# A change to a kernel

A Trainium2 kernel in raw Bass. Each change is traced through the code before it is run; then its result is given, and at the end why.

## The inputs

From the reference program:

~~~python
D_MODEL = 2048
BATCH = 1
SEQ = 256
DEPTH = 2
DEC_BATCH = 1
DEC_SEQ = 64
PAST_LEN = 512
CHUNK = 64
QBLOCK = 128
HEAD_DIM = 64
MIX_WIDTH = D_MODEL
GROUP_WIDTH = MIX_WIDTH // 4
A_HEADS = GROUP_WIDTH // HEAD_DIM
A_KV_HEADS = 2
A_WINDOW = 128
A_WIN_CHUNKS = A_WINDOW // CHUNK
B_HEADS = 4
B_QK_DIM = 64
B_V_DIM = GROUP_WIDTH // B_HEADS
C_HEADS = 8
C_Q_RANK = 384
C_KV_RANK = 128
C_NOPE = 64
C_ROPE = 32
C_V_DIM = GROUP_WIDTH // C_HEADS
ROPE_THETA = 10000.0
D_HEADS = 8
D_HEAD_DIM = GROUP_WIDTH // D_HEADS
D_FF = 4 * D_MODEL
PLE_DIM = 256
NORM_EPS = 1e-6
NEG = -1e30
IN_SPLITS = (A_HEADS * HEAD_DIM, A_KV_HEADS * HEAD_DIM, A_KV_HEADS * HEAD_DIM,
             B_HEADS * 2 * B_QK_DIM, B_HEADS * 2 * B_QK_DIM, B_HEADS * B_V_DIM,
             C_Q_RANK, C_KV_RANK, C_ROPE,
             D_HEADS * D_HEAD_DIM, D_HEADS * D_HEAD_DIM, D_HEADS * D_HEAD_DIM, D_HEADS)
IN_WIDTH = sum(IN_SPLITS)
kernel_name = 'hybrid_stream_encoder_step'
~~~

The reference program's inputs, by name, type and shape:

~~~text
x_prompt: float32 [1, 256, 2048]
x_sample: float32 [1, 64, 2048]
p_prompt: float32 [2, 1, 256, 256]
p_sample: float32 [2, 1, 64, 256]
cache_a_k: float32 [2, 1, 128, 2, 64]
cache_a_v: float32 [2, 1, 128, 2, 64]
cache_b_k: float32 [2, 1, 512, 4, 2, 64]
cache_b_v: float32 [2, 1, 512, 4, 128]
cache_c_kv: float32 [2, 1, 512, 128]
cache_c_krope: float32 [2, 1, 512, 32]
cache_d_k: float32 [2, 1, 512, 8, 64]
cache_d_v: float32 [2, 1, 512, 8, 64]
cache_d_logf: float32 [2, 1, 512, 8]
g_mix: float32 [2, 2048]
w_in: float32 [2, 2048, 4392]
a_gq: float32 [2, 64]
a_gk: float32 [2, 64]
a_sinks: float32 [2, 8]
b_gq: float32 [2, 64]
b_gk: float32 [2, 64]
b_lq1: float32 [2, 64]
b_lk1: float32 [2, 64]
b_lq2: float32 [2, 64]
b_lk2: float32 [2, 64]
b_gout: float32 [2, 128]
c_gcq: float32 [2, 384]
c_wq_up: float32 [2, 384, 768]
c_gckv: float32 [2, 128]
c_wkv_up: float32 [2, 128, 1024]
c_gqn: float32 [2, 64]
c_gkn: float32 [2, 64]
c_gqr: float32 [2, 32]
c_gkr: float32 [2, 32]
d_gq: float32 [2, 64]
d_gk: float32 [2, 64]
d_bf: float32 [2, 8]
w_out: float32 [2, 2048, 2048]
g_mlp: float32 [2, 2048]
w_up: float32 [2, 2048, 8192]
w_down: float32 [2, 8192, 2048]
g_ple: float32 [2, 2048]
w_ple: float32 [2, 256, 2048]
w_ple_gate: float32 [2, 2048, 2048]
~~~

## The kernel

This version passes the check below. Parts that the changes do not touch are left out, as marked.

~~~python
import concourse.bass as bass
from concourse import mybir
from contextlib import ExitStack
DM, SEQ, DSEQ, PAST, DEPTH = 2048, 256, 64, 512, 2
TOK = SEQ + DSEQ
CHUNK, WINDOW = 64, 128
HD = 64
ROPE, CQR, CKVR = 32, 384, 128
FF, PLE = 8192, 256
EPS = 1e-6
NEG = -1e30
KB = DM // 128
UK = 2
XW = 256 + 128
RING = 4
FG = FF // DM
W_A, W_B, W_C, W_D = 0, 768, 2304, 2848
CEXT, DEXT = HD + ROPE, HD + 2
KEYS = PAST + DSEQ
ALLK = KEYS + SEQ
T_ID, T_TRI, T_NDA, T_NDB, T_MC, T_MD, T_NDS, T_COS, T_SIN, T_END = (
# ... lines 22 to 25 left out
VOFF, _n = {}, 0
for _name, _w in VECS:
    VOFF[_name] = _n
    _n += _w
VW = _n
GROUPS = "AABBCCDD"
MAPS = 4
def items_of(group):
    return [((0, 1), 0, 128), ((2, 3), 128, 128)] if group == "B" else [((m,), m * HD, HD) for m in range(MAPS)]
ITEMS = [(j, maps, col, w) for j, g in enumerate(GROUPS) for maps, col, w in items_of(g)]
N_ITEMS = len(ITEMS)
N_MAPS = MAPS * len(GROUPS)
def build(nc, I, O):
# ... lines 39 to 42 left out
    with ctx:
        f32r = mybir.dt.float32r
        top = [nc.sbuf_base + (-nc.sbuf_base) % 64]
        def sb(name, shape, dtype=f32, at=None):
            words = 1
            for n in shape[1:]:
                words *= n
            if at is None:
                at = top[0]
                top[0] += 4 * (words + (-words) % 8)
            return nc.alloc_sbuf_tensor_at(name, shape, dtype, offset=at)
        def sem(name):
            return ctx.enter_context(nc.semaphore(name))
        at = top[0]
        x = sb("x", [128, KB, TOK])
        proj_b = sb("proj_b", [128, 3, 1536], at=at)
        early = top[0]
# ... lines 60 to 62 left out
        xw = sb("xw", [128, KB, XW], f32r, early)
        xv = sb("xv", [128, KB, 256], f32r, early + 4 * KB * XW)
        kext = sb("kext", [128, 7, MAPS, CEXT])
# ... lines 66 to 71 stand in the diff
        at = top[0]
        kT = sb("kT", [128, MAPS, ALLK])
        qT = sb("qT", [128, MAPS, TOK])
        vtok = sb("vtok", [128, 7, 256])
        prob = sb("prob", [128, 4, 960])
        probT = sb("probT", [128, 704])
        xhi = sb("xhi", [128, KB, TOK], f32r, at)
        xlo = sb("xlo", [128, KB, TOK], f32r, at + 4 * KB * TOK)
        assert at + 8 * KB * TOK <= top[0]
# ... lines 81 to 87 stand in the diff
        ones = sb("ones", [128, 128])
        eps = sb("eps", [128, 1])
        at = top[0]
        arena = sb("arena", [128, KB * TOK])
        hlo = sb("hlo", [128, KB, TOK], f32r, at)
        proj_d = arena[:, 0:3 * 1544].rearrange("p (t n) -> p t n", t=3)
        plout = arena[:, :].rearrange("p (b n) -> p b n", b=KB)
        otok = sb("otok", [128, 3, 256])
        otmp = sb("otmp", [128, 3, 256])
        flog = sb("flog", [128, 7, 8])
        fcum = sb("fcum", [128, 7, 8])
        fsm = sb("fsm", [128, 8, 24])
# ... lines 100 to 112 left out
        at = top[0]
        proj_ac = sb("proj_ac", [128, 3, 768], at=at)
# ... lines 115 to 122 left out
        sq = prob[:, :, :].rearrange("p a b -> p (a b)")
        ps = ctx.enter_context(nc.psum_tensor("ps", [128, 8, 512], f32))
        psf = ps[:, :, :].rearrange("p b n -> p (b n)")
        ident = table[:, T_ID:T_ID + 128]
        tri = table[:, T_TRI:T_TRI + 128]
        cos = table[:, T_COS:T_COS + 48].rearrange("p (t n) -> p t n", t=3)
        sin = table[:, T_SIN:T_SIN + 48].rearrange("p (t n) -> p t n", t=3)
        def proj(g):
            return proj_ac if g in "AC" else proj_b if g == "B" else proj_d
        def v(name):
            w = dict(VECS)[name]
            return vec[:, VOFF[name]:VOFF[name] + w]
        raw_loaded = [sem(f"raw_loaded{i}") for i in range(RING)]
        unit_used = sem("unit_used")
# ... lines 137 to 139 left out
        wout_added = sem("wout_added")
# ... lines 141 to 155 left out
        proj_copied = sem("proj_copied")
        sq_ready = sem("sq_ready")
        ssq_ready = sem("ssq_ready")
        root_ready = sem("root_ready")
        group_ready = sem("group_ready")
        prep_full = sem("prep_full")
        prep_copied = [sem("prep_copied_act"), sem("prep_copied_dve")]
        ext_ready = sem("ext_ready")
        lat_full = sem("lat_full")
        lat_copied = [sem("lat_copied_act"), sem("lat_copied_dve")]
        fz_ready = sem("fz_ready")
        fz_act = sem("fz_act")
        flog_ready = sem("flog_ready")
        fcum_full = sem("fcum_full")
# ... lines 170 to 180 left out
        job_out = sem("job_out")
        oT_full = sem("oT_full")
        hid_copied = sem("hid_copied")
        mix_loaded = sem("mix_loaded")
        vec_loaded = sem("vec_loaded")
        kc_loaded = sem("kc_loaded")
        vc_loaded = sem("vc_loaded")
        fc_loaded = sem("fc_loaded")
# ... lines 189 to 205 left out
        UNITS, TAIL0 = 408, 108
# ... lines 207 to 218 left out
        CHUNK_AT = {c[0]: c for cs in WIN.values() for c in cs}
        GROUP_OF = {c[0]: g for g, cs in WIN.items() for c in cs}
        N_WIN = len(CHUNK_AT)
        DONE_A, DONE_B, DONE_D, DONE_C = 2, 5, 9, 11
        FILL = {0: {"prep": 7, "copied": 1, "T0": 9, "T1": 7, "T2": 10, "V2": 1, "T3": 9, "V3": 1, "out": 3},
                1: {"prep": 3, "copied": 1, "T0": 8, "T1": 11, "V1": 1, "T2": 10, "V2": 1, "T3": 9, "V3": 1, "out": 3},
                2: {"prep": 8, "copied": 1, "S0": 3, "T0": 12, "V0": 2, "T1": 10, "out": 8},
                3: {"prep": 10, "copied": 1, "S0": 5, "T0": 12, "T1": 14, "V1": 2, "out": 8}}
# ... lines 227 to 234 stand in the diff
            return [(no, u, t) for no, units, _, _, _ in WIN[g] for u in range(units) for t in range(3)]
        AT, OUT_AT = {}, {}
        STREAM = [(no, u) for no, u, t in pieces("A") if t == 0]
        N_UP = len(STREAM)
        N_WU = sum(c[1] for c in CHUNK_AT.values())
        _todo = pieces("B") + pieces("D") + pieces("C")
        for _j, _places in FILL.items():
# ... lines 242 to 245 left out
        assert not _todo and len(STREAM) == N_WU
        for _round, _jobs in enumerate(((4, 5), (6, 7))):
# ... lines 248 to 255 stand in the diff
                    _n += _w
            assert _n == KB * _parts
        assert len(STREAM) == TAIL0
        POS = {unit: i for i, unit in enumerate(STREAM)}
# ... lines 260 to 265 left out
        USED, _n = {}, N_UP
        for _j in range(len(GROUPS)):
# ... lines 268 to 274 stand in the diff
        KEYS_AT = {j: USED[j - 1, "PREP"] + RING if j else RING for j in range(len(GROUPS))}
# ... lines 276 to 284 left out
        NORM = {n: i for i, n in enumerate(["A", "B", "O2", "O3", "C", "L4", "L5", "D"])}
        N_NORM = len(NORM)
# ... lines 287 to 300 left out
        KEXTENT = {"A": HD, "B": HD, "C": CEXT, "D": DEXT}
# ... lines 302 to 306 left out
            return psf[:, (q % 2) * 1024:(q % 2) * 1024 + 960]
# ... lines 308 to 315 stand in the diff
            return cached_keys(g) + DSEQ
        def kdT(j):
            return kT[0:KEXTENT[GROUPS[j]], :, :]
        def kext_of(g):
            w = KEXTENT[g]
            return kext[:, :, :, :].rearrange("p a b c -> p (a b c)")[:, 0:7 * MAPS * w].rearrange(
                "p (t m c) -> p t m c", t=7, m=MAPS)
        def qext_of(g):
            w = KEXTENT[g]
            return qext[:, :, :, :].rearrange("p a b c -> p (a b c)")[:, 0:3 * MAPS * w].rearrange(
                "p (t m c) -> p t m c", t=3, m=MAPS)
# ... lines 327 to 338 left out
        def cached_key_src(j, m, t):
            g = GROUPS[j]
            return kcache[:, t, m * HD:(m + 1) * HD] if g in "AB" else kext_of(g)[:, t, m, :]
# ... lines 342 to 348 stand in the diff
            if g == "A":
# ... lines 350 to 352 left out
        def _(sp):
            def hold(s, value):
                sp.wait_ge(s, value)
                sp.sem_inc(sp_passed, 1)
            def load(l, q4, u, dst_cols, src, tail=False):
# ... lines 358 to 360 left out
                else:
                    sp.wait_ge(unit_used, l * UNITS + 4 * q4 + u + 1)
# ... lines 363 to 515 left out
            def hold(s, value):
                pool.wait_ge(s, value)
                pool.sem_inc(pool_passed, 1)
# ... lines 519 to 545 left out
        KC = [1, 2, 3, 4, 6, 6, 7, 8]
        VC = [1, 2, 3, 4, 4, 4, 5, 6]
        @block.tensor
        def _(pe):
            mm = nc.tensor.matmul
            def hold(s, value):
                pe.wait_ge(s, value)
                pe.sem_inc(pe_passed, 1)
# ... lines 554 to 618 left out
            def w_out_block(l, r, b, part):
# ... lines 620 to 627 left out
                at = POS[f"out{r}", b // per_unit]
# ... lines 629 to 643 left out
            def prep(l, j):
                g = GROUPS[j] if j != "lat" else None
                for i, (what, m) in enumerate(PREP[j]):
# ... lines 647 to 650 left out
                    if what in ("q", "cq", "kn", "ckvn"):
# ... lines 652 to 659 left out
                        tr(ps[0:w, b, s:s + DSEQ], src(2)[0:DSEQ, :]).then_inc(prep_full, 1)
                    else:
                        for t in range(3 if g == "A" else 0, 4):
# ... lines 663 to 680 stand in the diff
                    else:
                        last.then_inc(unit_used, 3)
# ... lines 683 to 698 stand in the diff
                S, K, km = scores(q), KEXTENT[g], (0 if g == "A" else m)
# ... lines 700 to 731 left out
            def weigh_values(l, it):
                j, maps, col, w = ITEMS[it]
# ... lines 734 to 746 left out
            def attention(l, j):
# ... lines 748 to 756 left out
                for i, it in enumerate(its):
                    following = ITEMS[it + 1][1] if it + 1 in its else ()
                    fill(l, j, f"S{i}")
# ... lines 760 to 765 stand in the diff
                        for m in following:
# ... lines 767 to 786 left out
            for k in range(KB):
# ... lines 788 to 791 left out
                tr(ps[:, k % 8, 256:TOK], arena[0:DSEQ, k * 128:(k + 1) * 128]).then_inc(x_full, 1)
            pe.sem_inc(unit_used, RING)
            with pe.Fori(0, DEPTH) as l:
                hold(half_free, l * CHUNKS + 2)
                for no, u, t in pieces("A"):
                    w_in_piece(l, no, u, t)
                    if (no, u, t) == (0, 7, 2):
                        hold(acc_ready, l * 3 + 1)
                        for tile in range(3):
                            last = mm(ps[:, 3, tile:tile + 1], acc[:, tile * 128:(tile + 1) * 128], ones[:, 0:1],
# ... lines 802 to 831 stand in the diff
                    if g in "AB":
                        hold(kc_loaded, 16 * (l * KC[-1] + KC[j]))
# ... lines 834 to 882 left out
        def norm_views(name):
# ... lines 884 to 889 left out
            if name[0] == "L":
                return [(kext[:, :, :, 0:HD], 7, MAPS, HD, 0), (qext[:, :, :, 0:HD], 3, MAPS, HD, 28),
                        (qext[:, :, :, HD:CEXT], 3, MAPS, ROPE, 40)]
            return [(otok[:, :, :].rearrange("p t (h d) -> p t h d", d=128), 3, 2, 128, 0)]
# ... lines 894 to 900 stand in the diff
            if what == "cq":
                return cqT[:, m * TOK:(m + 1) * TOK], ps[:, b, 0:TOK]
# ... lines 903 to 906 left out
            K = KEXTENT[GROUPS[j]]
# ... lines 908 to 916 left out
        def _(act):
            A = nc.scalar.activation
            def halves(l, units):
                for n in units:
                    s = n % RING
                    _, _, nk, ncol, _ = CHUNK_AT[STREAM[n][0]]
                    act.wait_ge(raw_loaded[s], 16 * (l * SLOT + n // RING + 1))
                    act.wait_ge(unit_used, l * UNITS + n + 1)
                    A(whi[:, s, 0:nk * ncol], ring[:, s, 0:nk * ncol], ACT.Copy).then_inc(hi_ready, 1)
            def gain_pass(l):
                halves(l, (0,))
                act.wait_ge(half_free, l * CHUNKS + 2)
                for b in range(KB):
                    A(xw[:, b, 0:TOK], x[:, b, :], ACT.Copy, scale=gains[:, 0, b:b + 1]).then_inc(gained, 1)
                    if b in (2, 5, 8):
                        halves(l, (b // 3 + 1,))
            def upper_halves(l, n, slots=range(RING)):
                for s in slots:
                    act.wait_ge(raw_loaded[s], 16 * (l * SLOT + n + 1))
                    act.wait_ge(unit_used, l * UNITS + RING * n + s + 1)
                    A(whi[:, s, :], ring[:, s, :], ACT.Copy).then_inc(hi_ready, 1)
# ... lines 938 to 940 left out
                    A(t1[:, b % 2, :], t0[:, b % 2, :], ACT.Sigmoid).then_inc(sig_ready, 1)
# ... lines 942 to 954 stand in the diff
                    spans[w] = (min(lo, o), max(hi, o + t * h))
# ... lines 956 to 961 stand in the diff
                    act.wait_ge(prep_full, l * N_PREP + prep_no(j, i) + 1)
                    dst, src = prep_target(j, what, m, i % 4)
                    A(dst, src, ACT.Copy).then_inc(prep_copied[0], 1)
# ... lines 965 to 979 left out
            def attention(l, j):
                its = [i for i, it in enumerate(ITEMS) if it[0] == j]
                halves(l, HALVES.get((j, "copied"), ()))
                exps(l, j, its[0], ITEMS[its[0]][1])
# ... lines 984 to 989 stand in the diff
                    halves(l, HALVES.get((j, f"T{i}"), ()))
# ... lines 991 to 998 left out
                        exps(l, j, it + 1, following)
# ... lines 1000 to 1005 stand in the diff
                halves(l, HALVES.get((j, "out"), ()))
                if j == len(GROUPS) - 1:
                    upper_halves(l, TAIL0 // RING, (0, 1))
                for fb in range(2):
                    act.wait_ge(oT_full, l * 16 + 2 * j + fb + 1)
                    dst = hhi if GROUPS[j] == "D" else hid
                    A(dst[:, 2 * j + fb, :], ps[:, 4 - fb, 0:TOK], ACT.Copy).then_inc(hid_copied, 1)
            act.wait_ge(cleared, 1)
            with act.Fori(0, DEPTH) as l:
# ... lines 1015 to 1019 left out
                act.wait_ge(proj_copied, l * N_WIN + DONE_A)
                norm(l, "A")
                for j, g in enumerate(GROUPS):
                    if j == 2:
                        act.wait_ge(lam_in, l + 1)
                        A(lam[:, 2:4], lam[:, 0:2], ACT.Exp).then_inc(lam_exp, 1)
                        act.wait_ge(proj_copied, l * N_WIN + DONE_B)
                        norm(l, "B", HALVES[2, "prep"][0:1])
                        halves(l, HALVES[2, "prep"][1:])
                    if j == 4:
# ... lines 1030 to 1055 stand in the diff
                    attention(l, j)
# ... lines 1057 to 1073 left out
        def _(dve):
# ... lines 1075 to 1077 left out
            def done(ins):
                count[0] += 1
                ins.then_inc(step, 1)
                dve.wait_ge(step, here[0] + count[0])
            here = [None]
            def mul(out, a, b):
                return V.tensor_tensor(out, a, b, ALU.mult)
            def add(out, a, b):
                return V.tensor_tensor(out, a, b, ALU.add)
# ... lines 1087 to 1117 left out
            def copy_chunk(l, no):
                _, units, nk, ncol, c0 = CHUNK_AT[no]
# ... lines 1120 to 1124 left out
                for t in range(3):
                    if t < 2:
                        dve.wait_ge(proj_full, l * 2 * N_WIN + 2 * no + t + 1)
                    else:
                        dve.wait_ge(unit_used, l * UNITS + POS[no, units - 1] + 1 + RING)
# ... lines 1130 to 1135 left out
                V.scalar_tensor_tensor(out=dst[0:DSEQ, :], in0=src[DSEQ:128, :], scalar=rtok[0:DSEQ, 2:3], in1=dst[0:DSEQ, :],
                                       op0=ALU.mult, op1=ALU.add).then_inc(proj_copied, 1)
            def filled(l, j, place):
# ... lines 1139 to 1141 left out
                for r, b, part in OUT_AT.get((j, place), []):
# ... lines 1143 to 1146 left out
                    if b % OUT_UNIT[r] < OUT_UNIT[r] - 1:
                        dve.wait_ge(wout_full, l * KB // 2 + b // 2 + 1)
# ... lines 1149 to 1167 stand in the diff
                return proj(g)[:, :, a:b].rearrange("p t (h d) -> p t h d", d=d)
            def rope(x1, x2, c, s, a, b):
                mul(a, x2, s)
                done(mul(b, x1, s))
                mul(x1, x1, c)
# ... lines 1173 to 1178 stand in the diff
                    dve.wait_ge(prep_full, l * N_PREP + prep_no(j, i) + 1)
                    dst, src = prep_target(j, what, m, i % 4)
                    V.tensor_copy(dst, src).then_inc(prep_copied[1], 1)
            def bias_and_max(l, j, maps):
                g, hh = GROUPS[j], j % 2
                for m in maps:
# ... lines 1185 to 1203 left out
                    if g == "A":
                        sink = v("a_sinks")[:, q:q + 1].broadcast_to([128, 3])
                        done(V.tensor_tensor(mx[:, q, :], mx[:, q, :], sink, ALU.max))
                        V.tensor_tensor(es[:, q, :], sink, mx[:, q, :], ALU.subtract).then_inc(sink_ready, 1)
                    V.tensor_scalar(sm[:, q, :], mx[:, q, :], -scale_of(g), None, ALU.mult).then_inc(shift_ready, 1)
            def attention(l, j):
                g, hh = GROUPS[j], j % 2
# ... lines 1211 to 1216 stand in the diff
                    following = ITEMS[it + 1][1] if it + 1 in its else ()
# ... lines 1218 to 1237 left out
                        dve.wait_ge(out_ready, l * N_ITEMS + it)
# ... lines 1239 to 1244 stand in the diff
                    o = ps[:, 4, 0:3 * w].rearrange("p (t d) -> p t d", t=3)
# ... lines 1246 to 1251 left out
                    else:
                        done(last)
                        V.tensor_copy(otmp[:, 0, 0:1], otok[:, 0, 0:1]).then_inc(out_copied, 1)
                    filled(l, j, f"V{i}")
                if g == "B":
                    norm(l, f"O{j}")
                    gain(otok[:, :, :].rearrange("p t (h d) -> p t h d", d=128), v("b_gout"), 3, 2, 128).then_inc(job_out, 1)
                else:
                    V.tensor_copy(otmp[:, 0, 1:2], otok[:, 0, 0:1]).then_inc(job_out, 1)
# ... lines 1261 to 1283 left out
            with dve.Fori(0, DEPTH) as l:
# ... lines 1285 to 1299 left out
                gain(heads("A", 512, 640), v("a_gk"), 3, 2, HD).then_inc(group_ready, 1)
                for j, g in enumerate(GROUPS):
                    if j == 2:
# ... lines 1303 to 1307 left out
                        gain(heads("B", 512, 1024), v("b_gk"), 3, 8, HD).then_inc(group_ready, 1)
                    if j == 4:
# ... lines 1310 to 1314 left out
                        a = otmp[:, 0, 0:48].rearrange("p (t n) -> p t n", t=3)
                        b = otmp[:, 0, 48:96].rearrange("p (t n) -> p t n", t=3)
# ... lines 1317 to 1400 stand in the diff
                    prep(l, j)
# ... lines 1402 to 1405 left out
                dve.wait_ge(stored["D"], 16 * N_STORED["D"] * (l + 1))
# ... lines 1407 to 1417 left out
                with dve.Fori(0, FG) as g:
# ... lines 1419 to 1423 left out
                    for c in range(4):
                        for m in range(4):
                            block_done(l, MLP0 + 64 * g + 8 * c, 4 + 8 * g + c, m)
                            ins = V.scalar_tensor_tensor(out=t0[:, m % 2, :], in0=ps[:, 4 * (c % 2) + m, 0:TOK], scalar=0.0,
# ... lines 1428 to 1508 left out
    for tile, first in enumerate((0, 128, PAST)):
# ... lines 1510 to 1519 left out
    arrays, I, O = {}, {}, {}
# ... lines 1521 to 1523 left out
        I[name] = nc.dram_tensor(f"in_{name}", a.shape, mybir.dt.from_np(a.dtype), kind="ExternalInput").ap()
# ... lines 1525 to 1529 left out
~~~

## The check

Each version is built for the chip and then run in the instruction-level simulator with its race detector on. The run must end, and the outputs must be finite and agree with the reference within bounds. A version can fail by a data race, a semaphore race, a deadlock, NaN or inf, wrong values, a read of memory that it has not written, or a refusal by the build. The simulator fills memory that was never written with NaN and refuses most reads of bytes that still belong to an earlier tile.

## Change 1, to the kernel above

~~~diff
--- before.py
+++ after.py
@@ -66,6 +66,8 @@
         qext = sb("qext", [128, 3, MAPS, CEXT])
         cqT = sb("cqT", [128, 3 * TOK + 64])
         ckvT = sb("ckvT", [128, ALLK])
+        vtok5 = sb("vtok5", [128, 7, 256])
+        assert top[0] <= early + 4 * KB * (XW + 256)
         top[0] = early + 4 * KB * (XW + 256)
         kcache = sb("kcache", [128, 4, 256])
         wlo = sb("wlo", [128, RING, 1024], f32r, top[0] - 4 * RING * 1024)
@@ -81,7 +83,9 @@
         at = top[0]
         ring = sb("ring", [128, RING, 1024])
         rlo = sb("rlo", [128, RING, 1024], f32r, at)
+        at = top[0]
         whi = sb("whi", [128, RING, 1024], f32r)
+        ahead = sb("ahead", [128, 3072], at=at)
         table = sb("table", [128, T_END])
         vec = sb("vec", [128, VW])
         gains = sb("gains", [128, 3, KB])
@@ -227,8 +231,9 @@
         OUT_K = [(0, 8), (8, 12)]
         OUT_PARTS = (2, 1)
         OUT_UNIT = (1, 2)
-        OUT_FILL = {4: {"norm": 4, "lat": 8, "T0": 1, "T1": 1, "T2": 1, "T3": 1},
-                    5: {"lat": 8, "copied": 1, "T0": 2, "T1": 2, "T2": 2, "T3": 1},
+        LAT_AT = {(4, "lat"): 0, (4, "T0"): 1}
+        OUT_FILL = {4: {"norm": 4, "lat": 6, "T0": 2, "T1": 2, "T2": 2, "T3": 2},
+                    5: {"copied": 2, "T0": 3, "T1": 3, "T2": 3, "T3": 3},
                     6: {"norm": 4, "prep": 1, "T0": 1, "T1": 1, "T2": 1, "T3": 1},
                     7: {"prep": 1, "T0": 2, "T1": 2, "T2": 1, "T3": 1}}
         def pieces(g):
@@ -248,8 +253,8 @@
             _n, _parts = 0, OUT_PARTS[_round]
             for _j in _jobs:
                 for _place, _w in OUT_FILL[_j].items():
-                    if _place == "lat":
-                        STREAM += [("lat", 4 * (_j - 4) + i) for i in range(4)]
+                    if (_j, _place) in LAT_AT:
+                        STREAM += [("lat", 4 * LAT_AT[_j, _place] + i) for i in range(4)]
                     OUT_AT[_j, _place] = [(_round, (_n + i) // _parts, (_n + i) % _parts) for i in range(_w)]
                     STREAM += [(f"out{r}", b // OUT_UNIT[r]) for r, b, part in OUT_AT[_j, _place]
                                if part == 0 and b % OUT_UNIT[r] == 0]
@@ -268,7 +273,7 @@
             for _place in ("norm", "lat", "prep", "PREP", "copied", "S0", "T0", "V0", "S1", "T1", "V1",
                            "T2", "V2", "T3", "V3", "PV", "out", "OT"):
                 _n += sum(t == 2 for no, u, t in AT.get((_j, _place), []))
-                _n += 4 * (_place == "lat" and _j in (4, 5))
+                _n += 4 * ((_j, _place) in LAT_AT)
                 _n += sum(part == OUT_PARTS[r] - 1 and b % OUT_UNIT[r] == OUT_UNIT[r] - 1
                           for r, b, part in OUT_AT.get((_j, _place), []))
                 USED[_j, _place] = _n
@@ -308,8 +313,11 @@
         def transposed(it):
             b = 2 * (ITEMS[it][1][-1] % 2)
             return ps[:, b, :], ps[:, b + 1, :]
-        def lat_bank(i):
-            return (3 + i) % 5
+        def lat_bank(hh, i):
+            return 5 + i % 3 if hh else (3 + i) % 5
+        def latent_values(hh):
+            return vtok5 if hh else vtok
+        CUM = ps[:, 0, 0:56]
         def cached_keys(g):
             return WINDOW if g == "A" else PAST
         def samples(g):
@@ -342,7 +350,7 @@
         def values(j, col, w, t):
             g, hh = GROUPS[j], j % 2
             if g == "C":
-                return vtok[:, t, col:col + w]
+                return latent_values(hh)[:, t, col:col + w]
             if t < 4:
                 return vtok[:, t, 0:HD] if g == "A" else vtok[:, t, col:col + w]
             tile = {4: 2, 5: 0, 6: 1}[t]
@@ -663,18 +671,18 @@
                             src = kcache[:, t, 0:CKVR] if what == "ckvc" else cached_key_src(j, m, t)
                             last = tr(ps[0:src.shape[1], b, t * 128:(t + 1) * 128], src)
                         last.then_inc(prep_full, 1)
-            def latents(l, j):
-                hh = j - 4
+            def latents(l, hh):
                 hold(pad_cleared, l + 1)
                 a, d = prep_waits(l, "lat", len(PREP["lat"]))
                 hold(prep_copied[0], a)
                 hold(prep_copied[1], d)
                 if hh:
-                    hold(hid_copied, l * 16 + 2 * j)
+                    hold(wout_added, l * 2 * KB + OUT_AT[4, "T0"][0][1])
+                first = 5 * hh
                 w = [unit(l, POS["lat", 4 * hh + k])[:, 0:MAPS * CEXT] for k in range(3)]
                 for t in range(3):
                     for k in range(3):
-                        last = mm(ps[:, t, 0:MAPS * CEXT], cqT[:, k * TOK + t * 128:k * TOK + t * 128 + 128],
+                        last = mm(ps[:, first + t, 0:MAPS * CEXT], cqT[:, k * TOK + t * 128:k * TOK + t * 128 + 128],
                                   w[k], start=(k == 0), stop=(k == 2))
                     if t < 2:
                         last.then_inc(lat_full, 1)
@@ -683,16 +691,37 @@
                 wk = unit(l, POS["lat", 4 * hh + 3])[:, 0:512]
                 for i in range(7):
                     off = i * 128 if i < 5 else KEYS + (i - 5) * 128
-                    if i in (2, 3, 4):
-                        hold(lat_copied[1], l * 12 + 6 * hh + i - 1)
-                    if i == 5:
-                        hold(lat_copied[0], l * 8 + 4 * hh + 1)
-                    if i == 6:
-                        hold(lat_copied[1], l * 12 + 6 * hh + 4)
-                    last = mm(ps[:, lat_bank(i), :], ckvT[:, off:off + 128], wk, start=True, stop=True)
+                    if hh:
+                        if i < 3:
+                            hold(lat_copied[1], l * 12 + 6 + i + 1)
+                        elif i % 2:
+                            hold(lat_copied[0], l * 8 + 4 + (i - 3) // 2 + 1)
+                        else:
+                            hold(lat_copied[1], l * 12 + 6 + 3 + (i - 4) // 2 + 1)
+                    else:
+                        if i in (2, 3, 4):
+                            hold(lat_copied[1], l * 12 + i - 1)
+                        if i == 5:
+                            hold(lat_copied[0], l * 8 + 1)
+                        if i == 6:
+                            hold(lat_copied[1], l * 12 + 4)
+                    last = mm(ps[:, lat_bank(hh, i), :], ckvT[:, off:off + 128], wk, start=True, stop=True)
                     if i < 6:
                         last.then_inc(lat_full, 1)
                 last.then_inc(unit_used, 1)
+                if hh:
+                    hold(lat_copied[0], l * 8 + 8)
+                    hold(lat_copied[1], l * 12 + 12)
+            def cumulate(l):
+                hold(flog_ready, l + 1)
+                hold(fc_loaded, 16 * (l + 1))
+                for tiles in ([0, 1, 2, 3, 4], [5, 6]):
+                    for n, t in enumerate(tiles):
+                        rows = DSEQ if t == 4 else 128
+                        for e in tiles[:n]:
+                            mm(CUM[:, t * 8:(t + 1) * 8], ones[:, :], flog[:, e, :], start=(e == tiles[0]), stop=False)
+                        last = mm(CUM[:, t * 8:(t + 1) * 8], tri[0:rows, :], flog[0:rows, t, :], start=(n == 0), stop=True)
+                last.then_inc(fcum_full, 1)
             def score_map(l, q):
                 j, m = q // MAPS, q % MAPS
                 g = GROUPS[j]
@@ -760,6 +789,10 @@
                     if g == "B":
                         for m in following[0:1]:
                             score_map(l, j * MAPS + m)
+                    if (j, i) == (4, 0):
+                        latents(l, 1)
+                    if (j, i) == (5, 3):
+                        cumulate(l)
                     fill(l, j, f"T{i}")
                     transpose_probs(l, it)
                     if g != "B":
@@ -802,30 +835,18 @@
                                       start=True, stop=True)
                         last.then_inc(rms_summed, 1)
                 for j, g in enumerate(GROUPS):
-                    if j in (5, 6):
-                        hold(hid_copied, l * 16 + 2 * j)
                     if j == 4:
                         fill(l, j, "norm")
                         hold(hid_copied, l * 16 + 2 * j)
                         hold(group_ready, l * 4 + 3)
                         hold(kc_loaded, 16 * (l * KC[-1] + KC[4]))
                         prep(l, "lat")
-                    if g == "C":
-                        latents(l, j)
+                        latents(l, 0)
                         fill(l, j, "lat")
                     if j == 6:
                         fill(l, j, "norm")
-                        hold(flog_ready, l + 1)
-                        hold(fc_loaded, 16 * (l + 1))
-                        for tiles in ([0, 1, 2, 3, 4], [5, 6]):
-                            for n, t in enumerate(tiles):
-                                rows = DSEQ if t == 4 else 128
-                                for e in tiles[:n]:
-                                    mm(ps[:, 0, t * 8:(t + 1) * 8], ones[:, :], flog[:, e, :], start=(e == tiles[0]), stop=False)
-                                last = mm(ps[:, 0, t * 8:(t + 1) * 8], tri[0:rows, :], flog[0:rows, t, :], start=(n == 0), stop=True)
-                        last.then_inc(fcum_full, 1)
                     fill(l, j, "prep")
-                    if j in (1, 2, 3):
+                    if j in (1, 2, 3, 5, 6):
                         hold(hid_copied, l * 16 + 2 * j)
                     if j == 7:
                         hold(split_ready, l * 36 + 2)
@@ -894,7 +915,7 @@
         def sq_views(name):
             out, at = [], 0
             for _, t, h, w, _ in norm_views(name):
-                out.append(sq[:, at:at + t * h * w].rearrange("p (t h d) -> p t h d", t=t, h=h))
+                out.append((ahead if name in ("L5", "D") else sq)[:, at:at + t * h * w].rearrange("p (t h d) -> p t h d", t=t, h=h))
                 at += t * h * w
             return out
         def prep_target(j, what, m, b):
@@ -942,13 +963,12 @@
             def rms_root(l, n, src, dst):
                 act.wait_ge(rms_summed, l * N_RMS + n + 1)
                 A(dst, src, ACT.Sqrt, bias=eps[:, 0:1], scale=1.0 / DM).then_inc(rms_ready, 1)
-            def norm(l, name, beside=()):
-                n = l * N_NORM + NORM[name] + 1
+            def norm_squares(name):
                 for (src, t, h, w, _), dst in zip(norm_views(name), sq_views(name)):
                     last = A(dst, src, ACT.Square)
                 last.then_inc(sq_ready, 1)
-                halves(l, beside)
-                act.wait_ge(ssq_ready, n)
+            def norm_root(l, name):
+                act.wait_ge(ssq_ready, l * N_NORM + NORM[name] + 1)
                 spans = {}
                 for _, t, h, w, o in norm_views(name):
                     lo, hi = spans.get(w, (o, o))
@@ -956,6 +976,34 @@
                 for w, (lo, hi) in spans.items():
                     last = A(root[:, lo:hi], ssq[:, lo:hi], ACT.Sqrt, bias=eps[:, 0:1], scale=1.0 / w)
                 last.then_inc(root_ready, 1)
+            def norm(l, name, beside=()):
+                norm_squares(name)
+                halves(l, beside)
+                norm_root(l, name)
+            def latent_copies(l, hh):
+                for i in range(0, 7, 2):
+                    if i < 6:
+                        act.wait_ge(lat_full, l * 16 + 8 * hh + 2 + i + 1)
+                    else:
+                        act.wait_ge(unit_used, l * UNITS + POS["lat", 4 * hh + 3] + 1 + RING)
+                    src = ps[:, lat_bank(hh, i), :].rearrange("p (m d) -> p m d", m=MAPS)
+                    A(kext[:, i, :, 0:HD], src[:, :, 0:HD], ACT.Copy)
+                    A(latent_values(hh)[:, i, :].rearrange("p (m d) -> p m d", m=MAPS), src[:, :, HD:128], ACT.Copy)\
+                        .then_inc(lat_copied[0], 1)
+                act.wait_ge(lat_copied[1], l * 12 + 6 * hh + 6)
+                act.wait_ge(lat_copied[0], l * 8 + 4 * hh + 4)
+            def ahead_of(l, j, i):
+                if (j, i) == (4, 0):
+                    norm_root(l, "L5")
+                if (j, i) == (4, 1):
+                    act.wait_ge(fz_ready, 2 * l + 1)
+                    A(fsm[:, 2, :], fsm[:, 1, :], ACT.Exp, scale=-1.0).then_inc(fz_act, 1)
+                if (j, i) == (4, 2):
+                    norm_squares("D")
+                if (j, i) == (5, 0):
+                    act.wait_ge(fz_ready, 2 * l + 2)
+                    A(fsm[:, 5, :], fsm[:, 3, :], ACT.Ln).then_inc(fz_act, 1)
+                    norm_root(l, "D")
             def prep(l, j):
                 for i in range(0, len(PREP[j]), 2):
                     what, m = PREP[j][i]
@@ -984,6 +1032,9 @@
                 nb = cached_keys(GROUPS[j]) // 128
                 for i, it in enumerate(its):
                     following = ITEMS[it + 1][1] if it + 1 in its else ()
+                    if (j, i) == (4, 0):
+                        latent_copies(l, 1)
+                        norm_squares("L5")
                     halves(l, HALVES.get((j, f"S{i}"), ()))
                     if GROUPS[j] == "B":
                         exps(l, j, it + 1, following[0:1])
@@ -1000,6 +1051,7 @@
                     halves(l, HALVES.get((j, f"V{i}"), ()))
                     if GROUPS[j] == "B":
                         exps(l, j, it + 1, following[1:2])
+                    ahead_of(l, j, i)
                 if GROUPS[j] == "B":
                     act.wait_ge(out_copied, l * N_ITEMS + its[-1] + 1)
                     norm(l, f"O{j}")
@@ -1030,26 +1082,8 @@
                         act.wait_ge(proj_copied, l * N_WIN + DONE_C)
                         norm(l, "C")
                         prep(l, "lat")
-                    if g == "C":
-                        hh = j - 4
-                        for i in range(0, 7, 2):
-                            if i < 6:
-                                act.wait_ge(lat_full, l * 16 + 8 * hh + 2 + i + 1)
-                            else:
-                                act.wait_ge(unit_used, l * UNITS + POS["lat", 4 * hh + 3] + 1 + RING)
-                            src = ps[:, lat_bank(i), :].rearrange("p (m d) -> p m d", m=MAPS)
-                            A(kext[:, i, :, 0:HD], src[:, :, 0:HD], ACT.Copy)
-                            A(vtok[:, i, :].rearrange("p (m d) -> p m d", m=MAPS), src[:, :, HD:128], ACT.Copy)\
-                                .then_inc(lat_copied[0], 1)
-                        act.wait_ge(lat_copied[1], l * 12 + 6 * hh + 6)
-                        act.wait_ge(lat_copied[0], l * 8 + 4 * hh + 4)
-                        norm(l, f"L{j}")
-                    if j == 6:
-                        act.wait_ge(fz_ready, 2 * l + 1)
-                        A(fsm[:, 2, :], fsm[:, 1, :], ACT.Exp, scale=-1.0).then_inc(fz_act, 1)
-                        norm(l, "D")
-                        act.wait_ge(fz_ready, 2 * l + 2)
-                        A(fsm[:, 5, :], fsm[:, 3, :], ACT.Ln).then_inc(fz_act, 1)
+                        latent_copies(l, 0)
+                        norm(l, "L4")
                     if j in (0, 1, 3):
                         halves(l, HALVES[j, "prep"])
                     prep(l, j)
@@ -1149,19 +1183,22 @@
                     else:
                         dve.wait_ge(unit_used, l * UNITS + POS[f"out{r}", b // OUT_UNIT[r]] + 1 + RING)
                     add(x[:, b, :], ps[:, out_bank(b), 0:TOK], x[:, b, :]).then_inc(wout_added, 1)
-            def norm(l, name):
-                n = l * N_NORM + NORM[name] + 1
-                dve.wait_ge(sq_ready, n)
+            def norm_sums(l, name):
+                dve.wait_ge(sq_ready, l * N_NORM + NORM[name] + 1)
                 for (_, t, h, w, o), s in zip(norm_views(name), sq_views(name)):
                     last = V.tensor_reduce(ssq[:, o:o + t * h], s, X, ALU.add)
                 last.then_inc(ssq_ready, 1)
+            def norm_scale(l, name):
                 tot = sum(t * h for _, t, h, _, _ in norm_views(name))
-                dve.wait_ge(root_ready, n)
+                dve.wait_ge(root_ready, l * N_NORM + NORM[name] + 1)
                 done(V.reciprocal(rstd[:, 0:tot], root[:, 0:tot]))
                 for view, t, h, w, o in norm_views(name):
                     r = rstd[:, o:o + t * h].rearrange("p (t h) -> p t h", t=t).unsqueeze(3).broadcast_to([128, t, h, w])
                     last = mul(view, view, r)
                 done(last)
+            def norm(l, name):
+                norm_sums(l, name)
+                norm_scale(l, name)
             def gain(view, g, t, h, w):
                 return mul(view, view, g.unsqueeze(1).unsqueeze(1).broadcast_to([128, t, h, w]))
             def heads(g, a, b, d=HD):
@@ -1173,6 +1210,105 @@
                 done(mul(x2, x2, c))
                 V.tensor_tensor(x1, x1, a, ALU.subtract)
                 return add(x2, x2, b)
+            def latent_copies(l, hh):
+                for t in range(3):
+                    if t < 2:
+                        dve.wait_ge(lat_full, l * 16 + 8 * hh + t + 1)
+                    else:
+                        dve.wait_ge(unit_used, l * UNITS + POS["lat", 4 * hh + 2] + 1 + RING)
+                    V.tensor_copy(qext[:, t, :, :], ps[:, 5 * hh + t, 0:MAPS * CEXT].rearrange("p (m d) -> p m d", m=MAPS))\
+                        .then_inc(lat_copied[1], 1)
+                for i in (1, 3, 5):
+                    dve.wait_ge(lat_full, l * 16 + 8 * hh + 2 + i + 1)
+                    src = ps[:, lat_bank(hh, i), :].rearrange("p (m d) -> p m d", m=MAPS)
+                    V.tensor_copy(kext[:, i, :, 0:HD], src[:, :, 0:HD])
+                    V.tensor_copy(latent_values(hh)[:, i, :].rearrange("p (m d) -> p m d", m=MAPS), src[:, :, HD:128])\
+                        .then_inc(lat_copied[1], 1)
+            def latent_gains():
+                gain(kext[:, :, :, 0:HD], v("c_gkn"), 7, MAPS, HD)
+                done(gain(qext[:, :, :, :], vec[:, VOFF["c_gqn"]:VOFF["c_gqn"] + CEXT], 3, MAPS, CEXT))
+            def latent_keys(l, j):
+                a = otmp[:, 0, 0:192].rearrange("p (t m n) -> p t m n", t=3, m=MAPS)
+                b = otmp[:, 1, 0:192].rearrange("p (t m n) -> p t m n", t=3, m=MAPS)
+                c4 = cos.unsqueeze(2).broadcast_to([128, 3, MAPS, 16])
+                s4 = sin.unsqueeze(2).broadcast_to([128, 3, MAPS, 16])
+                rope(qext[:, :, :, HD:HD + 16], qext[:, :, :, HD + 16:CEXT], c4, s4, a, b)
+                dve.wait_ge(kc_loaded, 16 * (l * KC[-1] + KC[4]))
+                V.tensor_copy(kext[:, 0:4, :, HD:CEXT],
+                              kcache[:, 0:4, CKVR:CKVR + ROPE].unsqueeze(2).broadcast_to([128, 4, MAPS, ROPE]))
+                V.tensor_copy(kext[:, 4:5, :, HD:CEXT],
+                              proj_ac[:, 2:3, 512:544].unsqueeze(2).broadcast_to([128, 1, MAPS, ROPE]))
+                V.tensor_copy(kext[:, 5:7, :, HD:CEXT],
+                              proj_ac[:, 0:2, 512:544].unsqueeze(2).broadcast_to([128, 2, MAPS, ROPE]))\
+                    .then_inc(ext_ready, 1)
+            def forget_rows():
+                return [fsm[:, i, :] for i in range(7)]
+            def forget_input(l):
+                z, az, e, u, d, ln, r = forget_rows()
+                dve.wait_ge(proj_copied, l * N_WIN + DONE_D)
+                done(add(z.rearrange("p (t h) -> p t h", t=3), proj_d[:, :, 1536:1544],
+                         v("d_bf").unsqueeze(1).broadcast_to([128, 3, 8])))
+                done(V.tensor_scalar(az, z, -1.0, None, ALU.mult))
+                V.tensor_tensor(az, az, z, ALU.max).then_inc(fz_ready, 1)
+            def forget_log_input(l):
+                z, az, e, u, d, ln, r = forget_rows()
+                dve.wait_ge(fz_act, 2 * l + 1)
+                done(V.tensor_scalar(u, e, 1.0, None, ALU.add))
+                V.tensor_scalar(d, u, 1.0, 1e-30, ALU.subtract, ALU.add).then_inc(fz_ready, 1)
+            def forget_log(l):
+                z, az, e, u, d, ln, r = forget_rows()
+                dve.wait_ge(fz_act, 2 * l + 2)
+                done(V.reciprocal(r, d))
+                done(V.tensor_scalar(ln, ln, 1e-30, None, ALU.add))
+                done(mul(r, r, ln))
+                done(mul(r, r, e))
+                zt, rt = z.rearrange("p (t h) -> p t h", t=3), r.rearrange("p (t h) -> p t h", t=3)
+                for o, i, n in ((5, 0, 2), (4, 2, 1)):
+                    last = V.scalar_tensor_tensor(out=flog[:, o:o + n, :], in0=zt[:, i:i + n, :], scalar=0.0,
+                                                  in1=rt[:, i:i + n, :], op0=ALU.min, op1=ALU.subtract)
+                last.then_inc(flog_ready, 1)
+            def forget_keys(l, j):
+                hh = j % 2
+                K, Q = kext_of("D"), qext_of("D")
+                dve.wait_ge(kc_loaded, 16 * (l * KC[-1] + KC[j]))
+                sel = slice(hh * 4, hh * 4 + 4)
+                V.tensor_copy(K[:, 0:4, :, 0:HD], kcache[:, :, :].rearrange("p t (m d) -> p t m d", m=MAPS))
+                nk = proj_d[:, :, 512 + hh * 256:768 + hh * 256].rearrange("p t (m d) -> p t m d", m=MAPS)
+                nq = proj_d[:, :, hh * 256:(hh + 1) * 256].rearrange("p t (m d) -> p t m d", m=MAPS)
+                V.tensor_copy(K[:, 4:5, :, 0:HD], nk[:, 2:3, :, :])
+                V.tensor_copy(K[:, 5:7, :, 0:HD], nk[:, 0:2, :, :])
+                V.tensor_copy(Q[:, :, :, 0:HD], nq)
+                V.tensor_scalar(K[:, :, :, HD], fcum[:, :, sel], -(HD ** 0.5), None, ALU.mult)
+                V.memset(K[:, :, :, HD + 1], 1.0)
+                V.memset(Q[:, :, :, HD], 1.0)
+                V.tensor_scalar(Q[:, 0:2, :, HD + 1], fcum[:, 5:7, sel], HD ** 0.5, None, ALU.mult)
+                V.tensor_scalar(Q[:, 2:3, :, HD + 1], fcum[:, 4:5, sel], HD ** 0.5, None, ALU.mult)\
+                    .then_inc(ext_ready, 1)
+            def ahead_of(l, j, i):
+                if (j, i) == (4, 0):
+                    norm_sums(l, "L5")
+                if (j, i) == (4, 1):
+                    forget_input(l)
+                    norm_scale(l, "L5")
+                if (j, i) == (4, 2):
+                    latent_gains()
+                if (j, i) == (4, 3):
+                    latent_keys(l, 5)
+                if (j, i) == (5, 0):
+                    forget_log_input(l)
+                    norm_sums(l, "D")
+                if (j, i) == (5, 1):
+                    norm_scale(l, "D")
+                if (j, i) == (5, 2):
+                    forget_log(l)
+                    gain(heads("D", 0, 512), v("d_gq"), 3, 8, HD)
+                if (j, i) == (5, 3):
+                    dve.wait_ge(fcum_full, l + 1)
+                    V.tensor_copy(fcum[:, :, :], CUM.rearrange("p (t h) -> p t h", t=7))
+                    gain(heads("D", 512, 1024), v("d_gk"), 3, 8, HD).then_inc(group_ready, 1)
+                    dve.wait_ge(group_ready, 4 * l + 4)
+                if (j, i) == (6, 3):
+                    forget_keys(l, 7)
             def prep(l, j):
                 for i in range(1, len(PREP[j]), 2):
                     what, m = PREP[j][i]
@@ -1211,6 +1347,8 @@
                 its = [i for i, it in enumerate(ITEMS) if it[0] == j]
                 filled(l, j, "copied")
                 bias_and_max(l, j, ITEMS[its[0]][1])
+                if j == 4:
+                    latent_copies(l, 1)
                 for i, it in enumerate(its):
                     _, maps, col, w = ITEMS[it]
                     q = j * MAPS + maps[0]
@@ -1239,6 +1377,7 @@
                     V.tensor_copy(probT[:, 0:384], transposed(it)[0][:, 0:384]).then_inc(probT_copied[1], 1)
                     filled(l, j, f"T{i}")
                     bias_and_max(l, j, following[1:2] if g == "B" else following)
+                    ahead_of(l, j, i)
                     dve.wait_ge(out_ready, l * N_ITEMS + it + 1)
                     if it == its[0] and j:
                         dve.wait_ge(oT_full, l * 16 + 2 * j)
@@ -1317,84 +1456,14 @@
                         rope(proj_ac[:, :, 512:528], proj_ac[:, :, 528:544], cos, sin, a, b).then_inc(group_ready, 1)
                         prep(l, "lat")
                         filled(l, j, "norm")
-                    if g == "C":
-                        hh = j - 4
-                        for t in range(3):
-                            if t < 2:
-                                dve.wait_ge(lat_full, l * 16 + 8 * hh + t + 1)
-                            else:
-                                dve.wait_ge(unit_used, l * UNITS + POS["lat", 4 * hh + 2] + 1 + RING)
-                            V.tensor_copy(qext[:, t, :, :], ps[:, t, 0:MAPS * CEXT].rearrange("p (m d) -> p m d", m=MAPS))\
-                                .then_inc(lat_copied[1], 1)
-                        for i in (1, 3, 5):
-                            dve.wait_ge(lat_full, l * 16 + 8 * hh + 2 + i + 1)
-                            src = ps[:, lat_bank(i), :].rearrange("p (m d) -> p m d", m=MAPS)
-                            V.tensor_copy(kext[:, i, :, 0:HD], src[:, :, 0:HD])
-                            V.tensor_copy(vtok[:, i, :].rearrange("p (m d) -> p m d", m=MAPS), src[:, :, HD:128])\
-                                .then_inc(lat_copied[1], 1)
-                        norm(l, f"L{j}")
-                        gain(kext[:, :, :, 0:HD], v("c_gkn"), 7, MAPS, HD)
-                        done(gain(qext[:, :, :, :], vec[:, VOFF["c_gqn"]:VOFF["c_gqn"] + CEXT], 3, MAPS, CEXT))
-                        a = otmp[:, 0, 0:192].rearrange("p (t m n) -> p t m n", t=3, m=MAPS)
-                        b = otmp[:, 1, 0:192].rearrange("p (t m n) -> p t m n", t=3, m=MAPS)
-                        c4 = cos.unsqueeze(2).broadcast_to([128, 3, MAPS, 16])
-                        s4 = sin.unsqueeze(2).broadcast_to([128, 3, MAPS, 16])
-                        rope(qext[:, :, :, HD:HD + 16], qext[:, :, :, HD + 16:CEXT], c4, s4, a, b)
-                        dve.wait_ge(kc_loaded, 16 * (l * KC[-1] + KC[4]))
-                        V.tensor_copy(kext[:, 0:4, :, HD:CEXT],
-                                      kcache[:, 0:4, CKVR:CKVR + ROPE].unsqueeze(2).broadcast_to([128, 4, MAPS, ROPE]))
-                        V.tensor_copy(kext[:, 4:5, :, HD:CEXT],
-                                      proj_ac[:, 2:3, 512:544].unsqueeze(2).broadcast_to([128, 1, MAPS, ROPE]))
-                        V.tensor_copy(kext[:, 5:7, :, HD:CEXT],
-                                      proj_ac[:, 0:2, 512:544].unsqueeze(2).broadcast_to([128, 2, MAPS, ROPE]))\
-                            .then_inc(ext_ready, 1)
+                        latent_copies(l, 0)
+                        norm(l, "L4")
+                        latent_gains()
+                        latent_keys(l, 4)
                         filled(l, j, "lat")
                     if j == 6:
-                        z, az, e, u, d, ln, r = (fsm[:, i, :] for i in range(7))
-                        dve.wait_ge(proj_copied, l * N_WIN + DONE_D)
-                        done(add(z.rearrange("p (t h) -> p t h", t=3), proj_d[:, :, 1536:1544],
-                                 v("d_bf").unsqueeze(1).broadcast_to([128, 3, 8])))
-                        done(V.tensor_scalar(az, z, -1.0, None, ALU.mult))
-                        V.tensor_tensor(az, az, z, ALU.max).then_inc(fz_ready, 1)
-                        norm(l, "D")
-                        dve.wait_ge(fz_act, 2 * l + 1)
-                        done(V.tensor_scalar(u, e, 1.0, None, ALU.add))
-                        V.tensor_scalar(d, u, 1.0, 1e-30, ALU.subtract, ALU.add).then_inc(fz_ready, 1)
-                        gain(heads("D", 0, 512), v("d_gq"), 3, 8, HD)
-                        dve.wait_ge(fz_act, 2 * l + 2)
-                        done(V.reciprocal(r, d))
-                        done(V.tensor_scalar(ln, ln, 1e-30, None, ALU.add))
-                        done(mul(r, r, ln))
-                        done(mul(r, r, e))
-                        zt, rt = z.rearrange("p (t h) -> p t h", t=3), r.rearrange("p (t h) -> p t h", t=3)
-                        for o, i, n in ((5, 0, 2), (4, 2, 1)):
-                            last = V.scalar_tensor_tensor(out=flog[:, o:o + n, :], in0=zt[:, i:i + n, :], scalar=0.0,
-                                                          in1=rt[:, i:i + n, :], op0=ALU.min, op1=ALU.subtract)
-                        last.then_inc(flog_ready, 1)
-                        gain(heads("D", 512, 1024), v("d_gk"), 3, 8, HD).then_inc(group_ready, 1)
+                        forget_keys(l, 6)
                         filled(l, j, "norm")
-                        dve.wait_ge(group_ready, 4 * l + 4)
-                        dve.wait_ge(fcum_full, l + 1)
-                        done(V.tensor_copy(fcum[:, :, :], ps[:, 0, 0:56].rearrange("p (t h) -> p t h", t=7)))
-                    if g == "D":
-                        hh = j % 2
-                        K, Q = kext_of("D"), qext_of("D")
-                        dve.wait_ge(kc_loaded, 16 * (l * KC[-1] + KC[j]))
-                        if hh:
-                            dve.wait_ge(job_out, l * 8 + j + 1)
-                        sel = slice(hh * 4, hh * 4 + 4)
-                        V.tensor_copy(K[:, 0:4, :, 0:HD], kcache[:, :, :].rearrange("p t (m d) -> p t m d", m=MAPS))
-                        nk = proj_d[:, :, 512 + hh * 256:768 + hh * 256].rearrange("p t (m d) -> p t m d", m=MAPS)
-                        nq = proj_d[:, :, hh * 256:(hh + 1) * 256].rearrange("p t (m d) -> p t m d", m=MAPS)
-                        V.tensor_copy(K[:, 4:5, :, 0:HD], nk[:, 2:3, :, :])
-                        V.tensor_copy(K[:, 5:7, :, 0:HD], nk[:, 0:2, :, :])
-                        V.tensor_copy(Q[:, :, :, 0:HD], nq)
-                        V.tensor_scalar(K[:, :, :, HD], fcum[:, :, sel], -(HD ** 0.5), None, ALU.mult)
-                        V.memset(K[:, :, :, HD + 1], 1.0)
-                        V.memset(Q[:, :, :, HD], 1.0)
-                        V.tensor_scalar(Q[:, 0:2, :, HD + 1], fcum[:, 5:7, sel], HD ** 0.5, None, ALU.mult)
-                        V.tensor_scalar(Q[:, 2:3, :, HD + 1], fcum[:, 4:5, sel], HD ** 0.5, None, ALU.mult)\
-                            .then_inc(ext_ready, 1)
                     if j == 7:
                         dve.wait_ge(stored["C"], 16 * N_STORED["C"] * (l + 1))
                         split_heads(l, 6)
~~~

### Trace

1. The diff in order.
- Buffers: adds `vtok5`, 7168 bytes in the early region, and `ahead`, 3072 words at `whi`'s address.
- Schedule tables: `LAT_AT` moves the second latent unit set to (4,"T0"). `OUT_FILL` 4 and 5 are re-split, and `USED` follows.
- Names: `lat_bank(hh, i)`, `latent_values`, and `CUM` (bank 0).
- PE: `latents(l, hh)` uses banks 5-7 for hh=1 with new holds, `cumulate` runs at (5,3), and the `hid_copied` holds move.
- ACT: `sq_views` picks `ahead` for L5 and D, the norm is split, and `latent_copies` and `ahead_of` are added.
- DVE: the same split, `forget_*`, and `forget_keys(l, 7)` at (6,3). A `done` on the `fcum` copy and a `job_out` wait are gone.

2. Space. The early region has 4·16·640 = 40960 bytes. `kext` 10752 + `qext` 4608 + `cqT` 4096 + `ckvT` 3328 + `vtok5` 7168 = 29952, under the new assert (lines 60-62 are left out). `wlo` begins 12288 bytes below the region's end, at 28672, so it overlaps `vtok5`. It also covers `kcache`, which serves until job 7, so its use must come later than job 5's value reads.

3. `xv` also lies under `vtok5`. W_in pieces appear only ahead of the jobs (group A) and in FILL jobs 0-3. The `vtok5` writes wait on `lat_full` of hh=1, raised by PE matmuls issued after those. MATMULs complete in program order, so the old reads are over.

4. `ahead` over `whi`. Sizes: L5 is 1792+768+384 = 2944 words and D is 3·1024 = 3072; both fit. Could ACT `halves` write `whi` while squares live? `halves` indexes `CHUNK_AT[STREAM[n][0]]`, which holds no "lat" or "out" key, so only W_in units qualify. `upper_halves` comes at j=7, after ACT's `ssq_ready` wait for D. L5's squares are summed before ACT passes `norm_root(l, "L5")`, and D's squares come at (4,2). Reuse is ordered.

5. Stream. Round 0: 4+6+8 = 18, plus 2+12 = 14, gives 32 = KB·2. (4,"T0") starts at n=10, so b=5, part 0. The stream puts four lat units before out0/5; PE calls `latents(l, 1)` and then `fill(l, j, "T0")`. `USED` adds 4 there too.

6. Banks 5-7 for hh=1. `hold(wout_added, l * 2 * KB + 5)` covers blocks 0-4, whose parts are all issued by "lat". DVE adds them before attention, so the wait is reachable. Queries use banks 5,6,7. i=0,1,2 wait DVE 7,8,9; i=3 (bank 5) waits ACT 5, which is i=0; i=4 (bank 6) waits DVE 10, i=1; i=5 (bank 7) waits ACT 6, i=2; i=6 (bank 5) waits DVE 11, i=3. Each is the reader of that bank. The final holds 8 and 12 free all three before b=5 starts. `lat_full` gives 2+6 = 8 per half, matching `8 * hh`.

7. Can these wait in a cycle? Scores of map 0 precede. DVE runs `bias_and_max` and then copies; ACT runs `exps` and then copies. Neither needs the transposes that PE issues after `latents`. No cycle.

8. `kext`/`qext` overwritten during job 4: prep(4)'s transposes precede the hh=1 matmuls on PE, and the copies wait on `lat_full`. Job 4 reads `vtok`, job 5 `vtok5`.

9. Norm chain: L5 squares (4,0), sums (4,0), root at the end of (4,0), scale (4,1); D squares (4,2), sums and root (5,0), scale (5,1). The next `ssq` write follows DVE's `root_ready` wait, and the next `root` write follows a later `ssq_ready`. DVE sums come before its `out_ready` wait, so ACT's wait is served. `NORM` order stays L5 then D.

10. Forget gate: DVE `fz_ready` 1 (4,1), ACT `fz_act` 1, DVE `fz_ready` 2 (5,0), ACT `fz_act` 2, `forget_log` (5,2), `flog_ready`, PE (5,3). Every signal comes earlier than its waiter. The place of the `fc_loaded` DMA is left out.

11. `CUM` in bank 0 at (5,3): map 3 is q=23, banks 2 and 3, for scores and transposes. Bank 0 last held map 2's transposed probabilities, copied before its value matmuls. oT uses banks 4 and 3. DVE copies `CUM` before its `group_ready` increment and `forget_keys(l, 6)`, whose `ext_ready` comes before prep(6) can have its keys. The accumulation groups run one after another.

12. The Vector page of the Trainium skill warns that DRAIN does not make a same-engine read-after-write safe. The `fcum` copy lost its `done`; a later DVE gain increments `group_ready` and DVE waits for 4l+4 before any `fcum` read. ScalarE and VectorE queues are strict FIFO, and that increment fires on completion of a later instruction. Closed.

13. Does one fewer `done` per layer break `here[0] + count[0]`? The other dones merely move. How `here` is set is left out. `pe_passed` counts also change, and no waiter on it is shown.

14. `fill(l, 6, "norm")` now precedes `hold(hid_copied, l * 16 + 12)`, and round 1 needs hid 8-11. Is it unguarded? At j=4 the passing code also runs `fill` "norm", both parts of b=0,1, before its hold for hid 0-7. That implies, but does not prove, a guard inside `w_out_block`, in lines left out.

15. `forget_keys(l, 7)` at (6,3): `kext` was read by prep(6), long past. Keys for 7 load at `USED[6,"PREP"] + RING`, whose preceding units need only what is used by prep(6), so the wait should not hang. `fcum` and `proj_d` are ready. The removed `job_out` wait guarded nothing read here. `otmp` in `latent_keys` at (4,3) is scratch between markers on one engine, with dones between.

16. Weighing: no printed line shows a fault. The riskiest new access is the hh=1 latent writes into banks 5-7, closed by the `wout_added` hold and the two last `lat_copied` holds. The remaining doubt is the unseen hid guard, the `step` base and the `fc`/key loads. Forecast: it should pass.

Verdict before the run: it passes the check (chance of passing: 75 in 100).

### Result

The version failed with a data race.

~~~text
RaceCondition: Single-core race (core 0)
WRITE(hid_51) without proper synchronization with prior op READ(hid_51) which is PE instruction #2244, but this WRITE is only synchronized with PE instructions through #2238.
Prior Instruction I-5841 :  PE Matmult out=[dt.float32@ps_set+2560:[[4096, 128], [1, 320]]] in=[dt.float32@hid_51_set+3200:[[5120, 128], [1, 320]], dt.float32@ring_69_set+512:[[4096, 128], [1, 128]]] start_tensor_calc=False stop_tensor_calc=False tile_size=(128, 128) tile_position=(0, 0) 
Current Instruction I-10963 : ACT Activation wait:S[oT_full]>=R[Activation_tmp_10790] out=[dt.float32@hid_51_set+3200:[[5120, 128], [1, 320]]] in=[dt.float32@ps_set+2048:[[4096, 128], [1, 320]], 0, 1, 0] func=ActivationFunctionType.Copy  update:S[hid_copied]++1
~~~

## Trying a fix

Step 14 saw the move but supposed a guard. The message has ACT writing `hid` element 3200 = 10·320, block 10, from `ps` element 2048, bank 4: job 5's copy with fb=0, waiting on `oT_full`. The PE read of the same block, #2244, accumulates into bank 5: a round 1 output block, since `OUT_K[1]` is (8, 12). ACT is ordered only after PE #2238, and nothing makes #2244 follow the copy. Change 1 moved the job 6 hold for `l * 16 + 12` from the loop's top to after `fill(l, j, "norm")` and `fill(l, j, "prep")`, both of which read job 5's blocks. The repair must supply that count before the first round 1 fill. Moving it there keeps one hold. Job 5 places no fill before its own hold.

~~~diff
--- before.py
+++ after.py
@@ -845,7 +845,8 @@
                         fill(l, j, "lat")
                     if j == 6:
+                        hold(hid_copied, l * 16 + 2 * j)
                         fill(l, j, "norm")
                     fill(l, j, "prep")
-                    if j in (1, 2, 3, 5, 6):
+                    if j in (1, 2, 3, 5):
                         hold(hid_copied, l * 16 + 2 * j)
                     if j == 7:
~~~

At count 12 of the layer ACT has copied `hid` blocks 0 to 11, so every round 1 read follows its write. ACT needs only `oT_full`, which PE raised earlier, so no cycle forms. The number of PE holds stays the same, and `prep(l, 6)` still comes after the hold. What remains is a second fault in jobs 6 and 7, chiefly the early `forget_keys(l, 7)` waiting for a key load whose guard is left out. A pass is likelier than not. Chance of passing: 80 in 100.

The patched version passed the check.

The run confirms that with the hold for `l * 16 + 12` ahead of the round 1 fills the version passes, and shows no second fault; it was not run on a chip. The patch cures the fault: for job 6 it puts the hold back ahead of these fills, where it stood before the change. Their reads of blocks 8 and 9, which job 5's hold already covers, wait there too. The early `forget_keys(l, 7)`, the forecast's main doubt, stays in place.

## Why change 1 failed

The rule is from the overview page of the Trainium skill: engines run in parallel and are ordered only by semaphores. Program order on PE says nothing about what ACT has copied.

Before the change these fills were protected by `if j in (5, 6): hold(hid_copied, l * 16 + 2 * j)` at the top of the job loop. On a chip the projection could read stale `hid` and give wrong values (not run).

The trace in hindsight. Step 14 found the place: "`fill(l, 6, "norm")` now precedes `hold(hid_copied, l * 16 + 12)`". It then leaned on a guard inside `w_out_block`, because job 4 fills before its own hold. That is an inference from another round, and the race shows that no such guard orders the round 1 reads. Of `w_out_block` only the `def` line and `at = POS[f"out{r}", b // per_unit]` are printed, and neither is a guard.

The diff itself gave the evidence. The removed `hold` under `if j in (5, 6)` stood ahead of the job 6 fill, and the added 6 in `if j in (1, 2, 3, 5, 6)` stands behind it. In the old code the forget-gate wait on `flog_ready` stood after this fill, so it did not protect it.

Step 16 then said that "no printed line shows a fault", which is too strong, because the diff prints the move that left these fills with no printed wait for blocks 10 and 11. It kept the `hid` guard only as a remaining doubt and ranked the writes into banks 5-7 as riskier. The sum of 29952 in step 2 and the bank waits of step 6 hold. The patched version left those bank waits alone and passed.

To carry over. When a change moves a semaphore hold later in an engine's stream, list every instruction it now passes and the memory each one reads or writes. For each access of another engine that the hold ordered, find another order, direct or through other waits. A similar early read in another job does not show that a guard exists.
